# A change to a kernel

A Trainium2 kernel in Tile. Each change is traced through the code before it is run; then its result is given, and at the end why.

## The inputs

From the reference program:

~~~python
D_MODEL = 1024
BATCH = 1
SEQ = 128
DEPTH = 2
DEC_BATCH = 1
DEC_SEQ = 1024
PAST_LEN = 128
GRID_W = 64
N_ATT = (DEPTH + 1) // 2
N_CONV = DEPTH // 2
H_DIFF = 4
DH_DIFF = 64
DIFF_QK = H_DIFF * 2 * DH_DIFF
DIFF_V = H_DIFF * 2 * DH_DIFF
H_MLA = 8
Q_LORA = 256
KV_LORA = 128
QK_NOPE = 64
QK_ROPE = 32
V_MLA = 64
ATT_IN = 2 * DIFF_QK + DIFF_V + Q_LORA + KV_LORA + QK_ROPE
ATT_SPLITS = [DIFF_QK, 2 * DIFF_QK, 2 * DIFF_QK + DIFF_V, 2 * DIFF_QK + DIFF_V + Q_LORA,
              2 * DIFF_QK + DIFF_V + Q_LORA + KV_LORA]
ATT_OUT = DIFF_V + H_MLA * V_MLA
CONV_CH = 512
CONV_WIDTH = 31
POOL_CH = 512
POOL_WINDOWS = (2, 4, 8, 16)
POOL_GROUPS = len(POOL_WINDOWS)
POOL_GC = POOL_CH // POOL_GROUPS
CONV_IN = 2 * CONV_CH + POOL_CH
CONV_OUT = CONV_CH + POOL_CH
D_FF = 4 * D_MODEL
ROPE_BASE = 10000.0
Q_BLOCK = 128
NORM_EPS = 1e-5
DEEPNORM_ALPHA = (2 * DEPTH) ** 0.25
DEEPNORM_BETA = (8 * DEPTH) ** -0.25
kernel_name = 'hybrid_diffattn_mla_conformer_pool_dit'
~~~

The reference program's inputs, by name, type and shape:

~~~text
x_prompt: float32 [1, 128, 1024]
x_sample: float32 [1, 1024, 1024]
cache_diff_k: float32 [1, 1, 128, 4, 128]
cache_diff_v: float32 [1, 1, 128, 4, 128]
cache_mla_ckv: float32 [1, 1, 128, 128]
cache_mla_krope: float32 [1, 1, 128, 32]
c: float32 [1, 1024]
c_ctx: float32 [1024]
w_ada: float32 [2, 1024, 6144]
b_ada: float32 [2, 6144]
ln_mix_g: float32 [2, 1024]
ln_mix_b: float32 [2, 1024]
ln_mlp_g: float32 [2, 1024]
ln_mlp_b: float32 [2, 1024]
w_mlp_in: float32 [2, 1024, 4096]
w_mlp_out: float32 [2, 4096, 1024]
w_att_in: float32 [1, 1024, 1952]
w_uq: float32 [1, 256, 768]
w_ukv: float32 [1, 128, 1024]
q_norm_g: float32 [1, 256]
kv_norm_g: float32 [1, 128]
lam_q1: float32 [1, 64]
lam_k1: float32 [1, 64]
lam_q2: float32 [1, 64]
lam_k2: float32 [1, 64]
diff_norm_g: float32 [1, 128]
w_att_out: float32 [1, 1024, 1024]
w_conv_in: float32 [1, 1024, 1536]
conv_w: float32 [1, 31, 512]
conv_b: float32 [1, 512]
conv_norm_g: float32 [1, 512]
conv_norm_b: float32 [1, 512]
w_pool: float32 [1, 4, 128, 128]
pool_scale: float32 [1, 512]
w_conv_out: float32 [1, 1024, 1024]
~~~

## The kernel

This version passes the check below. Parts that the changes do not touch are left out, as marked.

~~~python
import math
from contextlib import ExitStack, contextmanager
import numpy as np
import concourse.bass as bass
import concourse.tile as tile
from concourse import mybir
from concourse.masks import make_identity
from concourse._compat import with_exitstack
F32 = mybir.dt.float32
F32R = mybir.dt.float32r
AF = mybir.ActivationFunctionType
ALU = mybir.AluOpType
# ... lines 13 to 28 left out
CW = 31
PADL = 15
POOLW = (2, 4, 8, 16)
def rope_table():
# ... lines 33 to 38 left out
    for half in (16, 8):
        r, c = ang(row, half).astype(np.float64), ang(col, half).astype(np.float64)
        outs.append(np.concatenate([np.cos(r), np.cos(r), np.cos(c), np.cos(c)], 1))
        outs.append(np.concatenate([-np.sin(r), np.sin(r), -np.sin(c), np.sin(c)], 1))
    return np.concatenate(outs, 1).astype(np.float32)
def pool_table():
    out = np.zeros((4, 4, 8), np.float32)
    for g, w in enumerate(POOLW):
        for e, (n, t0) in enumerate(((SEQ_S, 0), (SEQ_S, SEQ_S - 8), (P, 0), (P, P - 8))):
            t = np.arange(t0, t0 + 8)
            lo = np.maximum(t - w // 2, 0)
# ... lines 50 to 56 stand in the diff
    PE, ACT, DVE, POOL, SP = nc.tensor, nc.scalar, nc.vector, nc.gpsimd, nc.sync
    ST = {"a": ACT, "p": POOL, "s": SP}[CFG["st"]]
    LD = {"a": ACT, "p": POOL, "s": SP}[CFG["ld"]]
    dbg = dbg or {}
    def hi(eng, out, src):
        if eng == "a":
            ACT.copy(out, src)
        elif eng == "p":
            POOL.tensor_scalar(out, src, 1.0, 0.0, op0=ALU.mult, op1=ALU.add)
        else:
            DVE.tensor_copy(out, src)
    def lo(eng, out, src, h):
# ... lines 69 to 76 left out
    class Pipe:
        def __init__(self):
            self.gens = []
        def add(self, g, skip=0):
            if next(g, self) is not self:
                self.gens.append([g, skip])
        def step(self):
            left = []
            for it in self.gens:
# ... lines 86 to 89 left out
                left.append(it)
# ... lines 91 to 94 left out
    def run_all(g):
        for _ in g:
            pass
    class Order:
# ... lines 99 to 101 left out
        def __init__(self, bufs, rings={}):
# ... lines 103 to 110 left out
        def has(self, op):
            for b in op["take"]:
                if b in self.free:
                    if self.free[b] < op["take"].count(b):
                        return False
                else:
                    _, r, ids, _ = self.slots(b)
# ... lines 118 to 120 left out
        def take(self, op):
            for b in op["take"]:
# ... lines 123 to 135 left out
        def add(self, eng, ns, fn, deps=(), take=(), give=(), prio=None):
            op = dict(eng=eng, ns=ns, fn=fn, need=[d for d in deps if d is not None], take=take, give=give,
                      prio=(len(self.ops) if prio is None else prio, len(self.ops)), end=None)
            self.ops.append(op)
            return op
        def ready(self, op):
# ... lines 142 to 144 left out
        def emit(self, spare=None):
            todo = {}
            for op in sorted(self.ops, key=lambda p: p["prio"]):
                todo.setdefault(op["eng"], []).append(op)
            until = {e: 0 for e in todo}
            now, done, left = 0, [], len(self.ops)
            while left:
# ... lines 152 to 156 left out
                for e, ops in todo.items():
                    if until[e] > now:
                        later.append(until[e])
                        continue
                    for op in ops[: self.AHEAD]:
                        at = self.ready(op)
                        if at is None:
                            continue
                        if at > now:
                            later.append(at)
                            continue
                        if any(b in short for b in op["take"]) or not self.has(op):
                            short.update(op["take"])
# ... lines 170 to 177 left out
                    self.take(op)
                    op["end"] = until[e] = now + op["ns"]
                    done.append(op)
                    later.append(op["end"])
                    op["fn"]()
                if spare:
                    later.append(now + 100)
# ... lines 185 to 193 left out
    big = ctx.enter_context(tc.tile_pool(name="big", bufs=6))
    rawp = ctx.enter_context(tc.tile_pool(name="rawp", bufs=2))
    def raw_tile(name):
        return rawp.tile([P, 1024], F32, tag="raw", name=name)
    def phase(es, side):
        def mk(nm, b, **k):
            if "space" not in k:
                k["side"] = side
            return es.enter_context(tc.tile_pool(name=nm, bufs=b, reuse_waits="tile", **k))
        return mk
    wcount = [0]
    def load_w(src, pool, mid=None, engs=("a", "v"), name="w", keep=None, kept=None):
        n = wcount[0]
        wcount[0] += 1
        raw = raw_tile(f"raw{n}")
# ... lines 209 to 211 left out
        hi(engs[0], w[:, 0], raw)
        if kept is not None:
            SP.dma_start(out=w[:, 1].bitcast(F32), in_=kept)
        else:
            lo(engs[1], w[:, 1], raw, w[:, 0])
# ... lines 217 to 281 left out
        DVE.tensor_tensor(out=lpr, in0=lq[:, 0::2, :], in1=lq[:, 1::2, :], op=ALU.mult)
        ls = sp.tile([P, 2], F32, name="ls")
        DVE.tensor_reduce(out=ls, in_=lpr, axis=AX.X, op=ALU.add)
        le = sp.tile([P, 2], F32, name="le")
        ACT.activation(le, ls, AF.Exp)
        DVE.tensor_tensor(out=lam, in0=le[:, 0:1], in1=le[:, 1:2], op=ALU.subtract)
        DVE.tensor_scalar(lam, lam, float(LAM_INIT), None, op0=ALU.add)
# ... lines 289 to 292 left out
    def ada(l, s, h, sp, psm, pst, engs, raws=None, rb=3, ab_=1, between=None):
        c0 = s * D + h * 512
        def raw_half(name):
            return raws.tile([P, 1024], F32, tag="raw", bufs=rb, name=name) if raws else raw_tile(name)
# ... lines 297 to 302 left out
        for k2 in range(4):
# ... lines 304 to 308 left out
            for _ in range(CFG["bt"]) if between else ():
# ... lines 310 to 332 left out
        for c in range(2) if off_pe else ():
            parts = raw_half(f"ap{l}{s}{h}{c}").rearrange("p (i n) -> p i n", i=2).bitcast(F32R)
            hi("a", parts[:, 0], acc[:, c])
            lo(CFG["qe"][2], parts[:, 1], acc[:, c], parts[:, 0])
            for i in range(2):
                PE.matmul(ps[:2, :], pick[:, c, :], parts[:, i], start=c == 0 and i == 0 and not on_pe, stop=c == 1 and i == 1)
        am = sp.tile([P, 512], F32, tag="am", bufs=ab_, name=f"am{l}{s}{h}")[:2]
        hi(CFG["qe"][3], am, ps[:2, :])
# ... lines 341 to 348 left out
        DVE.tensor_tensor(out=mt[:, :, 4 * h : 4 * h + 4], in0=pt[:, :8].rearrange("p (k c) -> p c k", k=4), in1=b, op=ALU.add)
# ... lines 350 to 355 left out
    ab = {}
    def make_ab(key, l, s_sh, s_sc, ln):
        A = const.tile([P, 2, KD], F32, name=f"A{key}")
        B = const.tile([P, 2, KD], F32, name=f"B{key}")
        DVE.tensor_scalar(A, mods[l, s_sc], 1.0, None, op0=ALU.add)
# ... lines 361 to 368 left out
        ab[key] = (A, B)
    def make_xm(key, n, src, tmp, pst, engs=("p", "v"), xb=3):
        A, B = ab[key]
        xh = big.tile([P, KD, 384], F32R, tag="big", name=f"xh_{key}{n}")
        xl = big.tile([P, KD, 384], F32R, tag="big", name=f"xl_{key}{n}")
        segs = [(0, 384, 0)] if n < 2 else [(0, 256, 0), (256, 384, 1)]
        for k in range(KD):
# ... lines 376 to 378 left out
            t = tmp.tile([P, 384], F32, tag="xt", bufs=xb, name=f"xm_{key}{n}{k}")
            for s0, s1, c in segs:
                ACT.activation(t[:, s0:s1], ps[:, s0:s1], AF.Identity, scale=A[:, c, k : k + 1], bias=B[:, c, k : k + 1])
            hi(engs[0], xh[:, k, :], t)
            lo(engs[1], xl[:, k, :], t, xh[:, k, :])
# ... lines 384 to 388 left out
        st = sp.tile([P, 2, 6], F32, tag="bst", name=f"bst{i}")
# ... lines 390 to 431 left out
        DVE.tensor_tensor(out=t1, in0=src, in1=cos, op=ALU.mult)
# ... lines 433 to 439 left out
    def load_section(wpl, c0, n, raws=None, engs=("a", "v")):
        out = []
        for k2 in range(4):
            i = wcount[0]
            wcount[0] += 1
            raw = raws.tile([P, 1024], F32, tag="raw", bufs=8, name=f"raw{i}") if raws else raw_tile(f"raw{i}")
            rv = raw.rearrange("p (m n) -> p m n", m=2)[:, :, :n]
            SP.dma_start(out=rv, in_=a["w_att_in"][0][k2 * 256 : (k2 + 1) * 256, c0 : c0 + n].rearrange("(m p) n -> p m n", p=P))
            for m in range(2):
                w = wpl.tile([P, 2, 512], F32R, tag="w", name=f"wa{i}{m}")
                hi(engs[0], w[:, 0, :n], rv[:, m])
                lo(engs[1], w[:, 1, :n], rv[:, m], w[:, 0, :n])
                out.append(w)
        return out
    def att_in_phase(x, es, wpl, ws):
        with es:
# ... lines 456 to 460 left out
            late = phase(first, "left")("ai_late", 1)
# ... lines 462 to 471 left out
            wuq = late.tile([P, 2, 2, 768], F32R, name="wuq")
            for k in range(2):
                raw = tmp.tile([P, 1024], F32, tag="qs", name=f"rawuq{k}")
                SP.dma_start(out=raw[:, :768], in_=a["w_uq"][0, k * P : (k + 1) * P, :])
                hi("a", wuq[:, 0, k, :], raw[:, :768])
                lo("v", wuq[:, 1, k, :], raw[:, :768], wuq[:, 0, k, :])
            wkv = late.tile([P, 2, 2, 512], F32R, name="wkv")
# ... lines 479 to 491 left out
            def mla_v(t, slot):
                c0 = {**{i: i * P for i in range(NS)}, "ctx": SEQ_S, "prompt": TOK}[slot]
                ps = psu.tile([P, 512], F32, tag="mm", name=f"mv{slot}")
                mm3(ps, [ckvT[:, i, c0 : c0 + P] for i in range(2)], [wkv[:, i, 1, :] for i in range(2)], True, True)
                if slot == "prompt":
                    vmp = tmp.tile([P, 512], F32, tag="stg", bufs=CFG["stg"], name="vmp")
# ... lines 498 to 511 left out
            ck = tmp.tile([P, 512], F32, tag="stg", bufs=CFG["stg"], name="ck")
            SP.dma_start(out=ck, in_=a["cache_diff_k"][0, 0].rearrange("t h d -> t (h d)"))
            cv = tmp.tile([P, 512], F32, tag="stg", bufs=CFG["stg"], name="cv")
# ... lines 515 to 521 left out
            kc = tmp.tile([P, 512], F32, tag="stg", bufs=CFG["stg"], name="kc")
# ... lines 523 to 537 left out
            kpp = late.tile([P, P], F32, name="kpp")
            def project(ws, t, n, name):
                ps = (psu if name == "sec_q" and t % 2 else psm).tile([P, 512], F32, tag="mm", name=f"{name}{t}")
# ... lines 541 to 543 left out
            def sec_a(t, ps):
# ... lines 545 to 590 left out
                for hf in range(2):
                    pq = psu.tile([P, 512], F32, tag="mm", name=f"uq{t}{hf}")
                    for k in range(2):
                        mm3(pq[:, :384], [cq[:, i, k * P : (k + 1) * P] for i in range(2)],
                            [wuq[:, i, k, hf * 384 : (hf + 1) * 384] for i in range(2)], k == 0, k == 1)
                    ACT.activation(qs[:, hf * 4 : hf * 4 + 4, 0:96], pq[:, :384].rearrange("p (h e) -> p h e", h=4), AF.Copy, scale=-(96 ** -0.5))
# ... lines 597 to 602 left out
                for hf in range(2):
                    pq = pst.tile([P, 512], F32, tag="t", name=f"qmt{t}{hf}")
# ... lines 605 to 612 left out
                        st = tmp.tile([P, 512], F32, tag="stg", bufs=CFG["stg"], name=f"qmp{hf}")
# ... lines 614 to 634 left out
                    so = tmp.tile([P, 4, P], F32, tag="stg", bufs=CFG["stg"], name=f"{nm}o{t}{g}")
# ... lines 636 to 651 left out
                    kp = tmp.tile([P, 512], F32, tag="stg", bufs=CFG["stg"], name="kprm")
# ... lines 653 to 660 left out
                so = tmp.tile([P, 512], F32, tag="stg", bufs=CFG["stg"], name=f"pro{slot}")
                DVE.tensor_copy(so, pt)
                ST.dma_start(out=pd_d[:, slot, :], in_=so)
            def sec_v(t, ps):
# ... lines 665 to 668 left out
                else:
                    vp = tmp.tile([P, 512], F32, tag="stg", bufs=CFG["stg"], name="vprm")
# ... lines 671 to 674 left out
            def sec_q(t, ps):
                qv = qx.tile([P, 512], F32, tag="qraw", name=f"qraw{t}")
                ACT.activation(qv, ps, AF.Copy, scale=-0.125)
                if t < NS:
                    rq = tmp.tile([P, 8, 64], F32, tag="rop", name=f"rq{t}")
# ... lines 680 to 696 left out
                    ps = psu.tile([P, 512], F32, tag="mm", name=f"mk{pair}{n}")
# ... lines 698 to 702 left out
                ps = psu.tile([P, 512], F32, tag="mm", name=f"mkp{pair}")
# ... lines 704 to 712 left out
            qx = pool("ai_qx", CFG["qx"])
# ... lines 714 to 723 left out
    def attention_phase():
        ot = [[big.tile([P, KD, 384], F32R, tag="big", name=f"o{part}{n}") for part in range(2)] for n in range(3)]
        with ExitStack() as es:
# ... lines 727 to 730 left out
            vp = pool("at_v", 2)
# ... lines 732 to 736 left out
            def o_parts(k, rows, tok0, n, eh, el, f32src):
                done = 0
                while done < n:
                    c, off = divmod(tok0 + done, 384)
                    m = min(n - done, 384 - off)
                    oh, ol = ot[c][0][rows, k, off : off + m], ot[c][1][rows, k, off : off + m]
# ... lines 743 to 837 left out
            class PromptDiff(Prompt):
# ... lines 839 to 849 left out
                def plan(self, od, pr, after):
# ... lines 851 to 854 left out
                    def out():
                        self.ou = ep.tile([P, TOK], F32, tag="e", name="pdou")[:, :512]
                        DVE.tensor_copy(self.ou, self.po)
                    def parts(f):
                        for h in range(HD):
                            o_parts(h, slice(0, P), SEQ_S, P, "a" if f else None, None if f else "v", self.ou[:, h * P : (h + 1) * P])
# ... lines 861 to 882 left out
                        def out(g=g):
                            self.f = sp.tile([P, 2, P], F32, tag="pmv", bufs=1, name=f"pmv{g}")
                            for j in range(2):
                                ACT.copy(self.f[64 * j : 64 * j + 64], self.po[:64].rearrange("p (a j n) -> p j a n", a=2, j=2)[:, j])
# ... lines 887 to 891 left out
            class Unit:
# ... lines 893 to 904 left out
                def plan_tr(self, od, pr, ready, av_ns):
# ... lines 906 to 916 left out
                    if self.j:
                        for g in range(3):
                            a = od.add("pe", av_ns[g], lambda g=g: self.av(g), self.pair.ends if g == 0 else [a],
                                       take=("t",) if g == 0 else (), give=("pt", "pt"), prio=pr + pri["AV"] + g)
# ... lines 921 to 942 left out
            class DiffUnit(Unit):
# ... lines 944 to 950 left out
                def plan(self, od, n):
# ... lines 952 to 960 left out
                    if self.j:
                        o = od.add("a", 330, self.out, [self.last_av], give=("t",), prio=pr + self.pri["O"])
                        self.pair.head.outs.append(o)
                        if self.pr == 3:
                            hd = self.pair.head
                            w = DiffNorm(lambda: hd.ou, SEQ_S, self.h, lambda: hd.sums).plan(od, hd.outs, pr + self.pri["N"])
                            od.add("p", 4600, lambda: o_put(self.h, slice(0, P), 0, None, SEQ_S, ("p", "p"), hd.ou), [w], prio=pr + self.pri["N"] + 205)
# ... lines 968 to 998 left out
                def out(self):
                    pr, hd = self.pr, self.pair.head
                    ACT.copy(hd.ou[:, pr * 256 : (pr + 1) * 256], self.pair.po[:, :256])
            class MlaUnit(Unit):
                pri = CFG["mpri"]
                lo_pool = CFG["mlp"]
# ... lines 1005 to 1008 left out
                def plan(self, od, n):
                    pr = 100 * n
                    sc = []
                    for c in range(3):
                        sc.append(od.add("pe", 519, lambda c=c: self.score(c), sc[-1:], take=("s",) if c == 0 else (), prio=pr + self.pri["S"] + c))
                    self.scored = sc[-1]
                    mx = od.add("v", 1350, self.maxes, sc, prio=pr + self.pri["MX"])
                    ex = od.add("a", 1420, self.exps, [mx], take=("e",), give=("s",), prio=pr + self.pri["EX"])
                    self.plan_tr(od, pr, ex, (710, 710, 710))
                    if self.j:
                        hd = self.pair.head
                        o = od.add("a", 370, self.out0, [self.last_av], prio=pr + self.pri["O"])
                        hd.outs.append(od.add("v", 430, self.out1, [o], give=("t",), prio=pr + self.pri["O"] + 1))
                        if self.pr == 3:
                            hd.norm_plan(od, pr + self.pri["N"])
# ... lines 1024 to 1050 left out
            class Head:
# ... lines 1052 to 1067 left out
                def norm_plan(self, od, pr):
                    w = od.add("v", 170, self.recips, self.outs, prio=pr)
                    w = od.add("v", 1300, self.diag, [w], take=("e",), prio=pr + 1)
                    for c in range(2):
                        b = od.add("pe", 870, lambda c=c: self.spread(c), [w], take=("t",), give=("e",) if c else (), prio=pr + 2 + c)
# ... lines 1073 to 1078 left out
            def load_head(i):
                hd = heads[i]
                hd.sums = sp.tile([P, 8], F32, tag="sums", bufs=3, name=f"sums{i}")
                if i < HD:
# ... lines 1083 to 1090 left out
                    hd.v = vp.tile([P, NK, 2, P], F32R, tag="v", name=f"v{h}")
                    SP.dma_start(out=hd.v.bitcast(F32), in_=vd_d[:, h])
                    hd.ou = raw_tile(f"ou{h}")
                else:
# ... lines 1095 to 1102 left out
                    if h % 2 == 0:
                        vt[0] = vp.tile([P, 2, NK, 2, 64], F32R, tag="v", name=f"vm{h}")
# ... lines 1105 to 1108 left out
            for i in range(HD + HM):
                for pr in range(4):
# ... lines 1111 to 1113 left out
                    pairs.append(p)
# ... lines 1115 to 1136 left out
            for prompt, n in zip((PromptDiff(), PromptMla()), CFG["pn"]):
# ... lines 1138 to 1140 left out
            with tc.manual_schedule(engines={mybir.EngineType.PE, mybir.EngineType.Activation, mybir.EngineType.DVE, mybir.EngineType.Pool}):
                od.emit()
        return ot
    def out_phase(l, ot, w_name, x_first, key, before=None):
        with ExitStack() as es:
# ... lines 1146 to 1151 left out
            def load(wpl, k):
                w[k] = load_w(a[w_name][0, k * P : (k + 1) * P, :], wpl, engs=("a", CFG["wo"][ks.index(k)]), name="wo")
            def product(t):
                pp = psm if l == 0 or t % 3 < 2 else psx
                pss = [pp.tile([P, 512], F32, tag="mm", name=f"op{l}{t}{h}") for h in range(2)]
# ... lines 1157 to 1161 left out
            if l == 0:
# ... lines 1163 to 1168 left out
                for i, k in enumerate(ks):
                    load(wp if i < 4 else wpl, k)
# ... lines 1171 to 1189 left out
            def tail(t, pss):
# ... lines 1191 to 1203 left out
                norm_tile(r, sp, f"o{l}{t}", on_act=CFG["op_act"])
                ST.dma_start(out=xres_d[t], in_=r)
                rs[t] = r
                if t % 3 == 2:
                    yield
                    x.append(make_xm(key, t // 3, rs, tmp, pst, engs=CFG["op_xm"], xb=CFG["oxb"]))
            for t in range(NT):
                pss = first[t] if t in first else product(t)
                if l == 0 and t in CFG["oa"]:
                    pipe.add(ada(0, 5, CFG["oa"].index(t), adp, (psa, "t"), (psa, "t"), CFG["ae"][3], adp), CFG["al"])
# ... lines 1214 to 1217 left out
    def mlp_phase(l, x, key, uy=None, cvs=None):
        last = l == 1
        NCH = FF // 256
        LAG = CFG["lag"] if uy else NCH
        with ExitStack() as es:
# ... lines 1223 to 1226 left out
            hp = pool("ml_h", 1)
# ... lines 1228 to 1238 left out
            for i in range(4):
                hp.tile([P, 2, 2, 384], F32R, tag=f"h{3 - i if l else i}", name=f"h{l}_{i}")
            turn = [0]
            def next_pool():
                turn[0] += 1
                return wl if turn[0] % 3 == 1 else wp
# ... lines 1245 to 1256 left out
            def m1(c, n, w):
                ht = hp.tile([P, 2, 2, 384], F32R, tag=f"h{hcount[0] % 4}", name=f"h{l}{c}{n}")
                hcount[0] += 1
                for m in range(2):
                    ps = ps1.tile([P, 512], F32, tag="mm", name=f"m1{l}{c}{n}{m}")
                    for k in range(KD):
                        wt = w[k // 4]
                        cols = slice((k % 4) * 256 + m * P, (k % 4) * 256 + (m + 1) * P)
                        mm3(ps[:, :384], [wt[:, i, cols] for i in range(2)], [x[n][i][:, k, :] for i in range(2)], k == 0, k == KD - 1)
# ... lines 1266 to 1271 left out
            RQ = CFG["rq"][l]
            def m2(c, t, hw, gs=None, quarters=None):
# ... lines 1274 to 1276 left out
                for h in range(2):
                    hs = slice(h * 512, (h + 1) * 512)
                    ps = ps2.tile([P, 512], F32, tag="mm", name=f"m2{l}{c}{t}{h}")
# ... lines 1280 to 1292 left out
            for n in range(3):
                with prio(CFG["m1_prio"][n]):
# ... lines 1295 to 1319 left out
            def finish(t, lt):
                dst = (o["y_sample"][0, t * P : (t + 1) * P, :] if t < NS else o["y_prompt"][0]) if last else xres_d[t]
                if last and t in CFG["fin_v"]:
# ... lines 1323 to 1330 left out
                if last:
                    (POOL if t < CFG["fin_pool"] else DVE).tensor_tensor(out=y[t], in0=y[t], in1=lt[:, 0, :], op=ALU.mult)
                    POOL.tensor_tensor(out=y[t], in0=y[t], in1=lt[:, 1, :], op=ALU.add)
                ST.dma_start(out=dst, in_=y[t])
            adas = [(*ls, h) for ls in (((1, 5),) if last else ((1, 0), (1, 1), (1, 2), (1, 3), (1, 4))) for h in range(2)]
# ... lines 1336 to 1344 left out
            for c in range(NCH - 1):
                if adas:
                    pipe.add(ada(*adas.pop(0), adp, (pst, "t"), (pst, "t"), CFG["ae"][2]))
                elif c == RQ and not last:
# ... lines 1349 to 1360 left out
                if end:
                    w2n = load2(c + 1)
                    if last:
                        tl = big.tile([P, 3, D], F32, tag="big", name="tail")
# ... lines 1365 to 1370 left out
                for n in range(3 if c < LAG else 2):
# ... lines 1372 to 1376 left out
                    if end:
                        hw.append((hts.pop((c + 1, n)), w2n))
                    if end and n == 2:
                        prompt_residual(xr8)
                    for t in CFG["eo"] if end and n == 2 else range(3 * n, 3 * n + 3):
# ... lines 1382 to 1386 left out
                    if end:
# ... lines 1388 to 1391 left out
                        if gp is None and not uy:
                            gp = hp.tile([P, 1536], F32, tag=f"h{3 * (c + 1) % 4}", name="gp")[:, :D]
                            load_bc(gp, gate_d[l, 5][1])
                        if not last:
                            x_next.append(make_xm(key, n, y, tmp, pst, engs=CFG["xm_engs"] if n < 2 else CFG["xm_last"]))
# ... lines 1397 to 1401 left out
            for c in range(LAG, NCH, 2):
# ... lines 1403 to 1406 left out
                for _ in range(CFG["ci"][(c - LAG) // 2]):
# ... lines 1408 to 1420 left out
                if end:
                    gp = hp.tile([P, 1536], F32, tag=f"h{hcount[0] % 4}", name="gp")[:, :D]
                    load_bc(gp, gate_d[l, 5][1])
                    prompt_residual(load_xr8())
                for t in CFG["eo"] if end else range(6, NT):
# ... lines 1426 to 1428 left out
            x_next.append(make_xm(key, 2, y, tmp, pst, engs=CFG["xm_last"]))
# ... lines 1430 to 1437 left out
    def conv_begin(cvs, i, x, w, psp, tmp, uy):
# ... lines 1439 to 1442 left out
        for n in range(2):
            pss = []
            for e in range(2):
                ps = psp.tile([P, 512], F32, tag="mm", name=f"ci{i}{n}{e}")
                for k in range(KD):
                    mm3(ps[:, :384], [w[e][:, h, k * P : (k + 1) * P] for h in range(2)], [x[n][h][:, k, :] for h in range(2)], k == 0, k == KD - 1)
                pss.append(ps)
                if e == 0:
                    sg = tmp.tile([P, 384], F32, tag="xt", bufs=3, name=f"csg{i}{n}")
                    ACT.activation(sg, ps[:, :384], AF.Sigmoid)
            for c0, m, d0 in pieces(n, PADL):
                DVE.tensor_tensor(out=u[:, d0 : d0 + m], in0=pss[1][:, c0 : c0 + m], in1=sg[:, c0 : c0 + m], op=ALU.mult)
        with prio(CFG["tapp"]):
            for j in range(CFG["tt"][i]):
# ... lines 1457 to 1464 left out
    def conv_phase(x, cvs, uyes):
# ... lines 1466 to 1472 left out
        if CFG["cvo"]:
            cp = pool("cv_c", 2)
        if not CFG["cvo"]:
# ... lines 1476 to 1485 left out
        Order.CHAIN = CFG["chain"]
        od = Order({}, {"raw": 2, "w": 4, "mm": 4, "sg": 3, "tap": 3, "cn": 3, "k": 2, "wdg": 2, "l": 2})
        def load(src, mid, lo_eng, pri, name):
            box = {}
            def dma():
                box["raw"] = raw = raw_tile(f"raw{name}")
                SP.dma_start(out=raw.rearrange("p (m n) -> p m n", m=mid), in_=src)
                box["w"] = wp.tile([P, 2, 1024], F32R, tag="w", name=name)
            w = d = box["op"] = od.add("sp", 2500, dma, take=("raw", "w"), prio=pri)
            w = od.add("a", 1050, lambda: hi("a", box["w"][:, 0], box["raw"]), [w], prio=pri)
            w = od.add(lo_eng, 1130 if lo_eng == "v" else 2300, lambda: lo(lo_eng, box["w"][:, 1], box["raw"], box["w"][:, 0]), [w], give=(("raw", d),), prio=pri)
            return box, w
        def proj(box, n, nm, ready, pri, give=()):
            def fn():
                box[nm, n] = ps = psm.tile([P, 512], F32, tag="mm", name=f"cv{nm}{n}")
                w = box["w"]
                for k in range(KD):
                    mm3(ps[:, :384], [w[:, i, k * P : (k + 1) * P] for i in range(2)], [x[n][i][:, k, :] for i in range(2)], k == 0, k == KD - 1)
            return od.add("pe", 3850, fn, ready + late[n], take=("mm",), give=give, prio=pri)
        late = [[], [], [od.add("x", CFG["late"], lambda: None)]]
        dgs, zs, gated, wrs, win, done, tabs = {}, {}, {}, {}, {}, {}, {}
        last = [None] * 3
        def conv_in(i, pri):
            (bg, rg), (ba, ra) = [load(W[:, c * P : (c + 1) * P].rearrange("(k p) n -> p k n", p=P), KD, CFG["clo"][2 * i + e], pri, f"wc{c}")
                                  for e, c in enumerate((4 + i, i))]
            for n in (2,):
                g = proj(bg, n, f"g{i}", [rg, ra], pri, (("w", bg["op"]),) if n == 2 else ())
                q = proj(ba, n, f"a{i}", [rg, ra], pri, (("w", ba["op"]),) if n == 2 else ())
                box = {}
                def sig(n=n, box=box):
                    box["sg"] = sp.tile([P, 384], F32, tag="sg", bufs=3, name=f"sg{i}{n}")
                    ACT.activation(box["sg"], bg[f"g{i}", n][:, :384], AF.Sigmoid)
                def mul(n=n, box=box):
                    for c0, m, d0 in pieces(n, PADL):
                        DVE.tensor_tensor(out=cvs["u", i][:, d0 : d0 + m], in0=ba[f"a{i}", n][:, c0 : c0 + m], in1=box["sg"][:, c0 : c0 + m], op=ALU.mult)
                s = od.add("a", 500, sig, [g], take=("sg",), give=(("mm", g),), prio=pri)
                gated[i, n] = od.add("v", 480, mul, [s, q], give=(("mm", q), ("sg", s)), prio=pri)
        never = dict(end=None, eng=None)
        class Taps:
            def __init__(self, i, c0, c1, at, npe):
                self.i, self.c0, self.c1, self.m = i, c0, c1, c1 - c0
                self.need = gated.get((i, min((c1 + PADL - 1) // 384, 2)))
                self.at, self.npe, self.v, self.ends = at or npe, npe, None, []
                self.first = od.add("y", 1, lambda: None, [never])
                self.through = od.add("y", 1, lambda: None, [never])
                for n, (b0, b1) in enumerate(CH):
                    if c0 < b1 and b0 < c1:
                        done.setdefault((i, n), []).append(self.through)
            def step(self, now, last):
# ... lines 1535 to 1537 left out
                op = dict(eng="v", ns=225 + self.m * 103 // 100, need=[need] if need else [], take=(), give=(), prio=None, end=None)
                at = od.ready(op)
                if at is None or at > now and not (last and self.v):
# ... lines 1541 to 1544 left out
                op["fn"] = lambda: conv_tap(cvs, self.i, j, self.c0, self.c1, not self.npe)
# ... lines 1546 to 1552 left out
        def pe_taps(i):
            npe = CFG["npe"][i]
            for n, (c0, c1) in enumerate(PCH[i] if npe else ()):
                box = {}
                def fn(c0=c0, c1=c1, box=box, n=n):
                    box["ps"] = psk.tile([P, 512], F32, tag="k", name=f"tp{i}{n}")[:, : c1 - c0]
                    for j in range(npe):
                        PE.matmul(box["ps"], dgs[i][:, j, :], cvs["u", i][:, j + c0 : j + c1], start=j == 0, stop=j == npe - 1)
                p = od.add("pe", npe * (c1 - c0) * 168 // 100, fn, [gated[i, min((c1 + PADL - 1) // 384, 2)], diags[i]], take=("k",),
                           give=(("wdg", diags[i]),) if n == len(PCH[i]) - 1 else (), prio=CFG["ppri"][i])
                over = [u for u in units if u.i == i and u.c0 < c1 and c0 < u.c1]
                def merge(c0=c0, c1=c1, box=box):
                    acc = cvs["acc", i][:, c0:c1]
                    DVE.scalar_tensor_tensor(out=acc, in0=box["ps"], scalar=vec("conv_b", i), in1=acc, op0=ALU.add, op1=ALU.add)
                m = od.add("v", 225 + (c1 - c0) * 103 // 100, merge, [p] + [u.first for u in over], give=(("k", p),), prio=-1)
                for u in over:
                    u.ends.append(m)
        units, diags = [], {}
        def diag(i):
            npe = CFG["npe"][i]
            def fn():
                dgs[i] = sp.tile([P, max(CFG["npe"]), P], F32, tag="wdg", bufs=2, name=f"wdg{i}")
                for j in range(npe):
                    ACT.activation(dgs[i][:, j, :], ident, AF.Copy, scale=convw[:, i, j : j + 1])
            if npe:
                diags[i] = od.add("a", 280 * npe, fn, take=("wdg",), prio=500 + i)
        def spare(e, now):
            if e == "v":
                live = [u for u in units if u.at < CW][: CFG["live"]]
                for force in (False, True):
                    for u in live:
# ... lines 1584 to 1586 left out
        def pool_in(gs, pri):
            zin = {g: [] for g in gs}
            ws = {g: load(W[:, (8 + g) * P : (9 + g) * P].rearrange("(k p) n -> p k n", p=P), KD, CFG["clo"][8 + g], pri, f"wz{g}") for g in gs}
            st = {}
            for g in gs:
                def start(g=g):
                    z = zs[g] = zp.tile([P, ZL], F32, tag="z", name=f"z{g}")
                    for c0, c1 in ((0, HB), (ZP, ZP + HB), (ZL - HB, ZL)):
                        POOL.memset(z[:, c0:c1], 0.0)
                st[g] = od.add("p", 150, start, [ws[g][1]], prio=pri)
            for n in range(3):
                for g in gs:
                    box, r = ws[g]
                    last[n] = q = proj(box, n, f"z{g}", [r], pri, (("w", box["op"]),) if n == 2 else ())
                    def out(g=g, n=n, box=box):
                        for c0, m, d0 in pieces(n, HB):
                            ACT.copy(zs[g][:, d0 : d0 + m], box[f"z{g}", n][:, c0 : c0 + m])
                    zin[g].append(od.add("a", 500, out, [q, st[g]], give=(("mm", q),), prio=pri))
            for g in gs:
                windows(g, zin[g], pri + CFG["wpri"])
        def windows(g, ready, pri):
            w, box = POOLW[g], {}
            e = CFG["we"][g]
            steps = w.bit_length() - 1
            def adds():
                s, ln = zs[g], ZL
# ... lines 1613 to 1617 left out
                box["s"] = s
            t = win[g, "adds"] = od.add(e, (2620 if e == "p" else 1300) * steps, adds, ready, take=(("tap", steps),), prio=pri)
            b0 = HB - w // 2
            def mean():
                s, z = box["s"], zs[g]
                for e, c0 in enumerate((0, SEQ_S - HB, SEQ_S + HB, ZN - HB)):
                    k = b0 + c0
                    DVE.tensor_tensor(out=s[:, k : k + HB], in0=s[:, k : k + HB], in1=tabs["pcnt"][:, g, e], op=ALU.mult)
                DVE.scalar_tensor_tensor(out=z[:, HB : HB + ZN], in0=s[:, b0 : b0 + ZN], scalar=1.0 / w, in1=z[:, HB : HB + ZN],
                                         op0=ALU.mult, op1=ALU.subtract)
            win[g] = od.add("v", 1700, mean, [t, tabs["op"]], give=(("tap", t),), prio=pri)
        oc = {}
        def parts(n):
            if n not in oc:
                oc[n] = [big.tile([P, KD, 384], F32R, tag="big", name=f"oc{part}{n}") for part in range(2)]
            return oc[n]
        def pool_out(g, n, pri):
            box = {}
            sc = vec("pool_scale", g)
            def fn():
                m = 384 if n < 2 else ZN - 768
                box["ps"] = psl.tile([P, 512], F32, tag="t", name=f"wp{g}{n}")
                PE.matmul(box["ps"][:, :m], wrs[g], zs[g][:, HB + n * 384 : HB + n * 384 + m], start=True, stop=True)
            def out(part):
                for c0, d0, q in [(0, 0, 384)] if n < 2 else [(0, 0, 256), (256 + HB, 256, 128)]:
                    oh, ol = [t[:, 4 + g, d0 : d0 + q] for t in parts(n)]
                    ps = box["ps"][:, c0 : c0 + q]
                    if part == 0:
                        ACT.activation(oh, ps, AF.Copy, scale=sc)
                    else:
                        DVE.scalar_tensor_tensor(out=ol, in0=ps, scalar=sc, in1=oh.bitcast(F32), op0=ALU.mult, op1=ALU.subtract)
            t = od.add("pe", 700, fn, [win[g], tabs["op"]], take=("l",), prio=pri)
            w = od.add("a", 500, lambda: out(0), [t, last[n]], prio=pri)
            od.add("v", 530, lambda: out(1), [w], give=(("l", t),), prio=pri)
        def norm(n, pri):
            xn, ready = {}, []
            need = [op for i in range(4) for op in done.get((i, n), ())] + [done.get(n - 1)]
            for j in range(3):
                t = 3 * n + j
                b = {}
                def tr(t=t, b=b):
                    c0 = t * P if t < NS else SEQ_S + PADL
                    b["ps"] = ps = psk.tile([P, 512], F32, tag="k", name=f"ct{t}")
                    for i in range(4):
                        PE.transpose(ps[:, i * P : (i + 1) * P], cvs["acc", i][:, c0 : c0 + P], ident)
# ... lines 1663 to 1673 left out
                def out(t=t, j=j, b=b):
                    xn[j] = cp.tile([P, 512], F32, tag="cn", bufs=3, name=f"cn{t}")
                    ACT.activation(xn[j], b["ps"], AF.Identity, scale=b["rs"][:, :1], bias=b["rs"][:, 1:2])
                p = od.add("pe", 450, tr, need, take=("k",), prio=pri)
                w = od.add("v", 760, stats, [p], prio=pri)
                w = od.add("p", 470, root, [w], prio=pri)
                w = od.add("v", 80, shift, [w], prio=pri)
                ready.append(od.add("a", 670, out, [w], take=("cn",), give=(("k", p),), prio=pri))
            for i in range(4):
                b = {}
                def back(i=i, b=b):
                    b["ps"] = ps = psl.tile([P, 512], F32, tag="t", name=f"cb{n}{i}")
                    for j in range(3):
                        PE.transpose(ps[:, j * P : (j + 1) * P], xn[j][:, i * P : (i + 1) * P], ident)
                def silu(i=i, b=b):
                    b["t"] = sp.tile([P, 384], F32, tag="sg", bufs=3, name=f"cs{n}{i}")
                    ACT.activation(b["t"], b["ps"][:, :384], AF.Silu, scale=vec("conv_norm_g", i), bias=vec("conv_norm_b", i))
                p = done[n] = od.add("pe", 340, back, ready, take=("l",), give=[("cn", r) for r in ready] if i == 3 else (), prio=pri)
                s = od.add("a", 560, silu, [p, last[n]], take=("sg",), give=(("l", p),), prio=pri)
                oh = CFG["ohi"]
                w = od.add(oh, 560, lambda i=i, b=b: hi(oh, parts(n)[0][:, i, :], b["t"]), [s, last[n]], prio=pri)
                od.add("v", 470, lambda i=i, b=b: lo("v", parts(n)[1][:, i, :], b["t"], parts(n)[0][:, i, :]), [w], give=(("sg", s),), prio=pri)
        def small():
            tabs["pcnt"] = sp.tile([P, 4, 4, HB], F32, tag="pcnt", bufs=1, name="pcnt")
            load_bc(tabs["pcnt"], a["pcnt"])
            for g in range(4):
                wrs[g] = sp.tile([P, P], F32, tag="wpr", bufs=4, name=f"wpr{g}")
                SP.dma_start(out=wrs[g], in_=a["w_pool"][0, g])
        tabs["op"] = od.add("sp", 2000, small, prio=250)
        for n, w in enumerate(CFG["cord"]):
            if isinstance(w, int):
                conv_in(w, 100 * n)
                diag(w)
            else:
                pool_in([int(c) for c in w], 100 * n)
        units += [Taps(i, 0, UA, CFG["tt"][i], 0) for i in range(4) if CFG["tt"][i] < CW] + [Taps(i, UA, UN, 0, CFG["npe"][i]) for i in CFG["tseq"]]
        for i in range(4):
            pe_taps(i)
        for n in range(3):
            norm(n, CFG["npri"])
            for g in (int(c) for w in CFG["cord"] if isinstance(w, str) for c in w):
                pool_out(g, n, CFG["npri"])
        wo = {}
        for k in (4, 5, 6, 7):
            box, _ = load(a["w_conv_out"][0, k * P : (k + 1) * P, :], 1, CFG["wolo"], CFG["wopri"], f"wo1{k}")
            wo[k] = box
        with tc.manual_schedule(engines={getattr(mybir.EngineType, e) for e in CFG["cman"]}):
# ... lines 1721 to 1725 left out
        return [oc[n] for n in range(3)], ({k: b["w"] for k, b in wo.items()}, psl, outer, close)
    es_in = ExitStack()
    wpl = phase(es_in, "left")("ai_w", CFG["wp"])
    with ExitStack() as es:
        pool = phase(es, "right")
        xp = pool("s0x", CFG["xb"])
# ... lines 1732 to 1734 left out
        with tc.manual_schedule(engines={mybir.EngineType.SP}):
            with ExitStack() as es2:
# ... lines 1737 to 1742 left out
                for s_ in range(2):
                    for h_ in range(2):
                        run_all(ada(0, s_, h_, ap_, (psm, "mm"), (pst, "t"), CFG["ae"][0], raws, 8, between=small))
                run_all(small)
                make_ab("a0", 0, 0, 1, None)
# ... lines 1748 to 1753 left out
                x[2] = make_xm("a0", 2, xs, tmp, pst, xb=2)
                ws = load_section(wpl, 1536, 416, raws, CFG["sa"])
                load_x(0)
            x[0] = make_xm("a0", 0, xs, tmp, pst, xb=2)
            load_x(1)
            x[1] = make_xm("a0", 1, xs, tmp, pst, xb=2)
    att_in_phase(x, es_in, wpl, ws)
    ot = attention_phase()
    wp = ctx.enter_context(tc.tile_pool(name="wp", bufs=4, side="right", reuse_waits="tile"))
# ... lines 1763 to 1766 left out
    oc, before = conv_phase(x, cvs, uyes)
    with ExitStack() as es:
        if CFG["spo"]:
            es.enter_context(tc.manual_schedule(engines={mybir.EngineType.SP}))
        x = out_phase(1, oc, "w_conv_out", False, "f1", before)
# ... lines 1772 to 1778 left out
def kernel(**inputs):
# ... lines 1780 to 1798 left out
    return tuple(r.results[0][f"out_{n}"] for n, _ in _OUTS)
~~~

## The check

Each version is built for the chip and then run in the instruction-level simulator with its race detector on. The run must end, and the outputs must be finite and agree with the reference within bounds. A version can fail by a data race, a semaphore race, a deadlock, NaN or inf, wrong values, a read of memory that it has not written, or a refusal by the build. The simulator fills memory that was never written with NaN and refuses most reads of bytes that still belong to an earlier tile. Tile gives a tile its slot at its first write; tiles of one tag take their slots in the order in which the code first writes them, while other ready work may be reordered; a deadlock over slots is found when the kernel is built. The race detector takes semaphore waits and drains, with what follows from them, as order. Queue order serves between TensorE's matmuls and transposes, except in the row-tile case below; on another engine it does not order a compute instruction's write after an earlier compute instruction's read, whatever the distance. It also counts as data races, when nothing orders them, two engines on one PSUM bank and 32-partition quadrant, reads included; two matmuls from different row tiles of one tiling mode into one bank and quadrant; and two Pool instructions in which different Q7 cores both read or both write the same 16 partitions, the cores being counted from each operand's start partition. A wait on an engine's compute instruction covers its earlier compute instructions. Most reads of SBUF or PSUM bytes last written under another tensor's name are refused, padding included.

## Change 1, to the kernel above

~~~diff
--- before.py
+++ after.py
@@ -50,7 +50,7 @@
             hi = np.minimum(t + w // 2 - 1, n - 1)
             out[g, e] = w / (hi - lo + 1).astype(np.float32)
     return out
-CFG = {'fin_v': (6, 7), 'eo': (8, 6, 7), 'xm_last': ('p', 'v'), 'cvo': 0, 'spo': 0, 'wt': 0, 'wopri': 2000, 'wolo': 'v', 'mk': (2, 3, 4, 5), 'al': 1, 'ab': 2, 'hp': (0, 2, 5, 7, 10, 12), 'oa': (2, 5), 'bt': 2, 'xb': 6, 'qe': 'aapa', 'wp': 10, 'sa': ('p', 'v'), 'ae': ('vvvvtttttttttttt', 'v', 'vp', 'va'), 'pn': (46, 62), 'dpri': {'AV': 279, 'TF': -71, 'T': 79, 'CB': 324, 'O': -91, 'RC': 21, 'EX': 285, 'MX': 29, 'LO': 71, 'HI': 12, 'S': -214, 'N': -247, 'NO': 34}, 'dlp': (0, 1, 2), 'mpri': {'AV': 298, 'TF': -153, 'T': -2, 'CB': 63, 'O': 155, 'RC': -35, 'EX': 194, 'MX': 108, 'LO': 298, 'HI': -84, 'S': -403, 'N': 48, 'NO': -214}, 'mlp': (), 'qx': 2, 'a0': 1, 'stg': 3, 'wa': 4, 'st': 'a', 'ld': 's', 'sp_prio': 0, 'm1_prio': (0, 0, 0), 'rq': (10, 10), 'wo': 'vvvvvvvv', 'op_act': True, 'op_xm': ('a', 'v'), 'fin_pool': 9, 'xm_engs': ('p', 'v'), 'lo': 'ppp', 'nd': (21, 21, 20, 16), 'npe': (8, 8, 8, 8), 'cord': ('32', 0, 1, 2, 3, '10'), 'tpri': 1000, 'npri': 0, 'wpri': 0, 'cpri': 0, 'we': 'pppp', 'oxb': 2, 'tseq': (0, 1, 2, 3), 'lag': 6, 'ci': (2, 1, 1, 0, 0), 'tt': (31, 31, 31, 31), 'tapp': 40, 'live': 4, 'pq': 2, 'sth': 6, 'chain': 60, 'ohi': 'a', 'ppri': (110, 210, 310, 410), 'late': 25000, 'clo': 'vvvvvvvvvvvv', 'cman': ('Activation', 'DVE', 'Pool'), 'tch': (((0, 369), (369, 1167)), ((0, 1167),), ((0, 1167),), ((0, 384), (384, 768), (768, 1167)))}
+CFG = {'fin_v': (6, 7), 'eo': (8, 6, 7), 'xm_last': ('p', 'v'), 'cvo': 0, 'spo': 0, 'wt': 0, 'wopri': 2000, 'wolo': 'v', 'mk': (2, 3, 4, 5), 'al': 1, 'ab': 2, 'hp': (0, 2, 5, 7, 10, 12), 'oa': (2, 5), 'bt': 2, 'xb': 6, 'qe': 'aapa', 'wp': 10, 'sa': ('p', 'v'), 'ae': ('vvvvtttttttttttt', 'v', 'vp', 'va'), 'pn': (46, 62), 'dpri': {'AV': 279, 'TF': -71, 'T': 79, 'CB': 324, 'O': -91, 'RC': 21, 'EX': 285, 'MX': 29, 'LO': 71, 'HI': 12, 'S': -214, 'N': -247, 'NO': 34}, 'dlp': (0, 1, 2), 'mpri': {'AV': 298, 'TF': -153, 'T': -2, 'CB': 63, 'O': 155, 'RC': -35, 'EX': 194, 'MX': 108, 'LO': 298, 'HI': -84, 'S': -403, 'N': 48, 'NO': -214}, 'mlp': (), 'qx': 2, 'a0': 1, 'stg': 3, 'wa': 4, 'st': 'a', 'ld': 's', 'sp_prio': 0, 'm1_prio': (0, 0, 0), 'rq': (10, 10), 'wo': 'vvvvvvvv', 'op_act': True, 'op_xm': ('a', 'v'), 'fin_pool': 9, 'xm_engs': ('p', 'v'), 'lo': 'ppp', 'nd': (21, 21, 20, 16), 'npe': (8, 8, 8, 8), 'cord': ('32', '10', 0, 1, 2, 3), 'tpri': 1000, 'npri': 0, 'wpri': 0, 'cpri': 0, 'we': 'pppp', 'oxb': 2, 'tseq': (0, 1, 2, 3), 'lag': 6, 'ci': (2, 1, 1, 0, 0), 'tt': (31, 31, 31, 31), 'tapp': 0, 'live': 4, 'pq': 2, 'sth': 6, 'chain': 60, 'ohi': 'a', 'ppri': (110, 210, 310, 410), 'late': 25000, 'clo': 'vvvvvvvvvvvv', 'cman': ('Activation', 'DVE', 'Pool'), 'tch': (((0, 369), (369, 1167)), ((0, 1167),), ((0, 1167),), ((0, 384), (384, 768), (768, 1167)))}
 @with_exitstack
 def trunk(ctx: ExitStack, tc: tile.TileContext, a: dict, o: dict, dbg=None):
     nc = tc.nc
~~~

### Trace

1. The diff has one hunk, the `CFG` line, with two altered entries.
 - `'cord'` goes from `('32', 0, 1, 2, 3, '10')` to `('32', '10', 0, 1, 2, 3)`. This moves `pool_in([1, 0])` from priority 500 to 100 and `conv_in(0..3)` from 100..400 to 200..500. It touches rings `raw`, `w`, `mm`, `sg`, `tap`, the list `last`, the order of `pool_out`, and reads of the six `big` tiles of `x`.
 - `'tapp'` goes from 40 to 0. It is the argument of `prio(CFG["tapp"])` around the taps in `conv_begin`.

2. `tapp`: does priority 0 break an order? The block only sets a scheduling preference, and `prio(CFG["m1_prio"][n])` already runs with 0. Operands and tiles are unchanged. DVE writes `u` before the taps in code order, so Tile still adds those waits. Nothing found here.

3. `cord`, names. `pe_taps`, `Taps`, `norm` and `pool_out` are built after the whole loop, so `gated`, `diags` and `win` all exist. `diag(w)` still follows `conv_in(w, ...)`. `tabs["op"]` is made before the loop. No KeyError arises from the new order.

4. `cord`, `ppri`. `pe_taps(0)` has priority 110 and `conv_in(0)` now 200, so taps sort ahead of the products they need. Does that stall the emitter? The loop `for op in ops[: self.AHEAD]` skips an op whose `ready` is None. Norm and `pool_out` ops, at priority 0, already sort ahead of everything: per n, 3 + 4 + 4 = 11, so 33 PE ops in all. `AHEAD` is among left-out lines. No failure is shown by this alone.

5. `cord`, ring `w` (4). Loads for z3, z2, z1, z0 take all four slots; each is given back by its n == 2 product. The conv loads follow as those return. `conv_in` needs two at once, taken separately, and both come back after its n = 2 product. No cycle in this ring.

6. `cord`, `last`. `last[n] = q = proj(...)` is set only in `pool_in`; its final value is the z0 product of the last `pool_in` group. It gates the writes to `oc`: `w = od.add("a", 500, lambda: out(0), [t, last[n]], prio=pri)`. The purpose follows from `big`: `bufs=6`, with x filling six slots (xh, xl for n = 0, 1, 2) and `parts(n)` asking for six more under tag "big". An `oc` tile for n = 2 can only get a slot when the x[2] pair is released.

7. Who reads x[2]? `proj` for n = 2, from `pool_in` and from `conv_in` (`for n in (2,):`, two products per i, eight in all). Before the change z0 n=2 had priority 500, after the conv products. Now it has priority 100, before all eight. So `last[2]` no longer covers the x[2] reads by `conv_in`. For n = 0 and 1 only `pool_in` reads x here, so those gates still hold.

8. Does some other dependency hold back the first write of `oc` for n = 2? `norm(2)` needs `done[(i, 2)]`, which passes through `gated[i, 2]`; that path is covered. `pool_out(g, 2)` needs only `win[g]`, `tabs["op"]` and `last[2]`; nothing from `conv_in`.

9. Approximate times in the emitter: `late` is 25000. Twelve z products at 3850 take about 46 µs, so z0 n=2 ends near 51 µs. Window adds for g=3 take 4 * 2620 = 10480 on Pool after z3 n=2 (about 30 to 35 µs), and the mean 1700. Thus `pool_out(3, 2)` is ready near 52 µs, with priority 0. The eight conv products need another 31 µs, and their weights come through ring `w`, released only by z n=2 products. The last ones run near 80 µs. The ACT `out(0)` for n = 2 is therefore emitted well before ACT's `hi("a", box["w"][:, 0], box["raw"])` of wc3 and wc7.

10. Consequence: Activation is in `cman`, so its emitted order is fixed. The four slots of x[0] and x[1] go to oc0 and oc1; oc2's first write on ACT waits for an x[2] tile to be released. That release waits for the `conv_in(3)` matmuls, whose weights need an ACT `hi` queued behind the waiting write. ACT waits on PE and PE on ACT: a cycle over slots, found at build.

11. Could the tile be overwritten instead, giving wrong values? Tile holds the slot until all accessors of x[2] are done, so the outcome is a wait, not a race. Lines 1721 to 1725 and `Order`'s take code are left out, but "big" is in no `take`, so the emitter does not see this slot.

12. Ranking: step 10 is the only fault; it depends on the estimated emission order, with a margin of tens of microseconds. The forecast is a deadlock over the `big` slots at build.

Verdict before the run: it deadlocks (chance of passing: 6 in 100).

### Result

The version deadlocked.

~~~text
DeadlockException: Deadlock detected!
Tile oc02_18701 (needed by I-18703, InstActivation from kernel.py::1646) is waiting for a slot of tag 'big' of pool 'big' (bufs=6); all of that tag's slots are held by oc00_18557, oc01_18649, oc10_18558, oc11_18650, xh_a12_18082, xl_a12_18083.
Tile rawwc2_18790 (needed by I-18791, InstDMACopy from kernel.py::1492) is waiting for a slot of tag 'raw' of pool 'rawp' (bufs=2); all of that tag's slots are held by rawwc1_18696, rawwc6_18745.
If the tiles on a line above must be live at the same time, raise bufs= for their tag or give some of them another tag.
  line 1796, in kernel: with _tile.TileContext(nc, schedule_with_timeline_sim=True) as tc:
~~~

## Trying a fix

Step 10 found it: ACT's first write of `oc02` (line 1646) waits for `xh_a12`/`xl_a12`. The blocked chain is already `rawwc2` behind `rawwc1` and `rawwc6`, not only `wc3`/`wc7`. `last[2]` must name the final x[2] reader, which `conv_in` now supplies.

~~~diff
--- before.py
+++ after.py
@@ -1511,5 +1511,5 @@
             for n in (2,):
                 g = proj(bg, n, f"g{i}", [rg, ra], pri, (("w", bg["op"]),) if n == 2 else ())
-                q = proj(ba, n, f"a{i}", [rg, ra], pri, (("w", ba["op"]),) if n == 2 else ())
+                last[n] = q = proj(ba, n, f"a{i}", [rg, ra], pri, (("w", ba["op"]),) if n == 2 else ())
                 box = {}
                 def sig(n=n, box=box):
~~~

With `'cord'` ending in 3, `last[2]` becomes the second product of `conv_in(3)`, so both `pool_out` and `norm` emit their n = 2 writes after the x[2] reads. The new risk is ring `l`: two `pool_out` products for n = 2 may hold both slots meanwhile, but no `conv_in` op takes `l` or `k`, so they drain. A stall through the unprinted `AHEAD`, or another fault hidden so far, remains possible but is less likely. Chance of passing: 85 in 100.

The patched version passed the check.

The run confirms that the deadlock over `big` is gone with both changes to `CFG` kept; the patched version was not run on a chip. The patch cures the fault. It emits the `oc` writes for n = 2 later: with six slots in `big`, they could not get theirs before the last x[2] read in any case. "`last[2]` must name the final x[2] reader" is too strict: naming every reader would serve too, while one name relies on `conv_in(3)` staying last in emission.

## Why change 1 failed

The rule comes from the code and the message: a slot of `big` is reused only after its old tile's last reader, and the emitter's `take` lists do not track `big`, so for `pool_out` only `last[n]` keeps an `oc` write from being emitted too early on Activation, whose order `cman` fixes. `norm(2)` is also held by `done`, which waits for all eight conv products. In the passing kernel `'10'` came last, at priority 500, after all conv products, so `last[2]` covered them.

On a chip. The build stops while the instructions are being ordered, so no program exists and nothing reaches a chip.

The trace in hindsight. Steps 6 to 8 and 10 decided it, and they hold.

Step 9 is false in "released only by z n=2 products": those return four slots, while eight conv weights need one each, and conv products also return theirs through `give=give`. The conclusion stands, though the jam comes earlier than the weights that step 10 looked at.

Step 1 needs a limit where it lists "the order of `pool_out`" among what the change touches: that loop takes only the strings of `cord`, and `'32'` stands before `'10'` in both versions, so its ops are added for g = 3, 2, 1, 0 either way. Only their place among the other ops can move.

Step 4 is false in "already sort ahead of everything": the `pool_in` ops of `'32'` also have priority 0 and were added earlier, so the tie on `len(self.ops)` puts them first. The count of 33 is right, and nothing later rests on the false words.

Step 9's times are estimates, and step 4 rested on the left-out `AHEAD`. The first result settles the doubt in step 11: the emitter did let the `big` wait through. The patched version passes with both entries changed, so `tapp` at 0 does no harm there; it was not run alone.

To carry over. When a change reorders work in a hand-written emission order, check that the dependencies standing for "last reader of a slot" still cover every reader of the old tile, by naming them all or one that comes after the rest, especially for a tag that the emitter's own `take` lists do not track.
